# A change to a kernel

A Trainium2 kernel in Tile. Each change is traced through the code before it is run; then its result is given, and at the end why.

## The inputs

From the reference program:

~~~python
D_MODEL = 1024
BATCH = 1
SEQ = 256
DEPTH = 2
N_A_LAYERS = DEPTH // 2
N_B_LAYERS = DEPTH - N_A_LAYERS
A_CHUNK = 128
A_GROUPS = 8
A_WIDTH = 2 * D_MODEL
A_GROUP_DIM = A_WIDTH // A_GROUPS
B_HEADS = 16
B_HEAD_DIM = D_MODEL // B_HEADS
B_BLOCK = 256
B_TOPK = 3
B_QCHUNK = 32
N_EXPERTS = 64
TOP_K = 8
N_GROUPS = 8
TOPK_GROUPS = 4
EXPERT_DIM = 256
SHARED_DIM = 256
ROUTED_SCALE = 2.5
MOE_ROW_BLOCK = 128
RMS_EPS = 1e-6
LN_EPS = 1e-5
NEG_INF = -1e30
DEPTH_2 = 4
N_MIXERS = 3
BLOCK = 128
ROPE_THETA = 10000.0
NORM_EPS = 1e-6
A_HEADS = 8
A_HEAD_DIM = D_MODEL // (2 * A_HEADS)
A_V_DIM = 2 * A_HEAD_DIM
A_IN = 4 * A_HEADS * A_HEAD_DIM + A_HEADS * A_V_DIM
B_HEAD_DIM_2 = D_MODEL // B_HEADS
B_IN = 3 * B_HEADS * B_HEAD_DIM_2
C_HEADS = 16
C_KV_HEADS = 2
C_GROUP = C_HEADS // C_KV_HEADS
C_HEAD_DIM = 64
WINDOW = 128
C_IN = (C_HEADS + 2 * C_KV_HEADS) * C_HEAD_DIM
ROPE_DIM = 64
FFN_HIDDEN = -(-8 * D_MODEL // (3 * 256)) * 256
N_A = (DEPTH_2 + 2) // 3
def setup_inputs(seed=0):
    out = dict(first_inputs(seed))
    for name, value in second_inputs(seed + 1).items():
        if name != "x":
            out[name + "_2"] = value
    return out
def setup_inputs(seed=0):
    import zlib
    import numpy as np
    out = dict(_drawn_inputs(seed))
    spreads = {}
    factors = {'norm_mix': 6.261,
     'a_b_in': 4.754,
     'a_ln_g': 8.0,
     'a_ln_b': 8.0,
     'a_b_s': 5.034,
     'kv_norm': 8.0,
     'kv_ada_b': 2.694,
     'c_sinks_2': 4.524,
     'norm_ffn': 5.451,
     'moe_bias': 4.111}
    for name, (base, spread) in spreads.items():
        noise = np.random.default_rng([zlib.crc32(name.encode()), seed]).standard_normal(out[name].shape)
        drawn = base * np.exp(spread * noise) if base else spread * noise
        out[name] = __import__('jax').numpy.asarray(drawn.astype(out[name].dtype))
    for name, factor in factors.items():
        out[name] = (out[name] * factor).astype(out[name].dtype)
    return out
~~~

## The kernel

This version passes the check below. Parts that the changes do not touch are left out, as marked.

~~~python
# ... lines 1 to 5 stand in the diff
from numpy import float32 as np_f32
F32 = mybir.dt.float32
F32R = mybir.dt.float32r
BF16 = mybir.dt.bfloat16
I32 = mybir.dt.int32
AF = mybir.ActivationFunctionType
OP = mybir.AluOpType
AX = mybir.AxisListType
D = 1024
S = 256
NE = 64
RMS_EPS = 1e-6
# ... lines 18 to 27 stand in the diff
DENSE = 2
CLASSES = [(128, 10), (64, 20), (32, 32)]
CAPS = [S] * DENSE + [c for c, n in CLASSES for _ in range(n)]
def place_order():
# ... lines 32 to 37 left out
    return [x for _, _, x in sorted(out)]
class Net:
    def __init__(self, ctx, tc, ins, out, taps=None, upto=None):
        self.tc, self.nc, self.i, self.out = tc, tc.nc, ins, out
        self.upto = upto
# ... lines 43 to 49 stand in the diff
    def phase(self, tags, banks, small=False):
        self.stack.close()
        self.ps = self.stack.enter_context(self.tc.tile_pool(name="ps", bufs=1, space=bass.MemoryType.PSUM,
                                                             reuse_waits="tile"))
        self.banks = banks
        self.pp = self.stack.enter_context(self.tc.tile_pool(name="pp", bufs=1, reuse_waits="tile"))
        self.rp = self.stack.enter_context(self.tc.tile_pool(name="rp", bufs=1, reuse_waits="tile")) if small else None
        self.tags = tags
        self.nload = 0
    def T(self, tag, shape, dt=F32):
        return self.pp.tile([128] + list(shape), dt, name=tag, tag=tag, bufs=self.tags[tag])
    def ts(self, n, p=128, dt=F32):
        return self.sm.tile([p, n], dt, name="sm", tag="sm", padded_shape=[128, 8])
    def col(self):
        return self.colp.tile([128, 8], F32, name="col", tag="col")
    def pw(self, tag, shape=(512,)):
        return self.ps.tile([128] + list(shape), F32, name=tag, tag=tag, bufs=self.banks[tag])
    def consts(self):
        nc, c = self.nc, self.cst
        it = self.T("a1", [128], I32)
        nc.gpsimd.iota(it, pattern=[[1, 128]], base=0, channel_multiplier=-1)
        self.ident = c.tile([128, 128], F32, name="ident")
        nc.vector.tensor_scalar(self.ident, it, 0.0, None, op0=OP.is_equal)
        self.gt = c.tile([128, 128], F32, name="gt")
        nc.vector.tensor_scalar(self.gt, it, 0.0, None, op0=OP.is_gt)
        self.le = c.tile([128, 128], F32, name="le")
        nc.vector.tensor_scalar(self.le, it, 0.0, None, op0=OP.is_le)
# ... lines 77 to 83 left out
        nc.gpsimd.iota(self.io, pattern=[[1, S]], base=0, channel_multiplier=0,
# ... lines 85 to 88 left out
        self.mhalf = c.tile([128, 2], F32, name="mhalf")
# ... lines 90 to 98 stand in the diff
        for j, src in enumerate(srcs):
            self.nc.sync.dma_start(t if len(srcs) == 1 else t[:, j], src)
        return t
    def parts(self, f, h, l):
        self.nc.scalar.copy(h, f)
        self.nc.vector.tensor_sub(l, f, h.bitcast(F32))
# ... lines 105 to 111 stand in the diff
        self.nc.gpsimd.dma_start(t, src.rearrange("(p k) -> p k", k=8))
        return t
    def bc(self, src, n):
        return bass.AP(tensor=src.tensor, offset=src.offset, ap=[[0, 128], [1, n]])
    def row(self, tag, src, n):
        t = self.T(tag, [n])
        self.nc.gpsimd.dma_start(t, self.bc(src, n))
        return t
    def rstd(self, srcs, n, eps):
        nc = self.nc
        ss = self.ts(len(srcs))
        for j, s in enumerate(srcs):
            junk = self.T("j", [s.shape[1]], BF16)
            nc.scalar.activation(junk, s, AF.Square, scale=1.0 / math.sqrt(n), accum_out=ss[:, j:j + 1])
        r, a = self.ts(1), self.ts(1)
        if len(srcs) == 2:
            nc.vector.tensor_scalar(a, ss[:, 0:1], ss[:, 1:2], eps, op0=OP.add, op1=OP.add)
        else:
            nc.vector.tensor_scalar(a, ss, eps, None, op0=OP.add)
        nc.gpsimd.tensor_tensor(r, a, self.mhalf[:, 0:1], op=OP.pow)
        return r
    def norm_row(self, x):
        r = self.rstd([x], D, RMS_EPS)
        xn = self.T("kx", [D])
        self.nc.vector.tensor_scalar(xn, x, r, None, op0=OP.mult)
        return xn
# ... lines 138 to 150 left out
    def to_T(self, xn, *mods):
        h = [(self.T("h4", [8, 128], F32R), self.T("h4", [8, 128], F32R)) for _ in mods]
        for n, ks, f in self.rows_to(xn, mods, lambda n, ks: self.T("n2", [4, 128])):
            self.parts(f, h[n][0][:, ks], h[n][1][:, ks])
        return h
    def to_full(self, xn, g, sh):
        hf = self.T("a8", [8, S])
# ... lines 158 to 166 left out
    def units_of(self, w, c0, n):
        wv = w.rearrange("(p k) n -> p k n", k=8)
        kn = 2048 // n
        return [self.load(wv[:, kn * j:kn * j + kn, c0:c0 + n], [kn, n]) for j in range(8 // kn)]
    def proj_rows(self, h, units, n, tag="A"):
        ws = [self.split(u) for u in units]
        kn = 8 // len(units)
        ps = [self.pw(tag), self.pw(tag)]
        for t in range(2):
            for k in range(8):
                hw, lw = ws[k // kn]
                if len(hw.shape) == 4:
                    wk = hw[:, :, k % kn, :], lw[:, :, k % kn, :]
                    o = ps[t][:, 0:n].rearrange("p (a b) -> p a b", a=2)
                else:
                    wk = hw[:, k % kn, :], lw[:, k % kn, :]
                    o = ps[t][:, 0:n]
                self.mm3(o, (h[t][0][:, k], h[t][1][:, k]), wk, k == 0, k == 7)
# ... lines 185 to 203 stand in the diff
        nc = self.nc
# ... lines 205 to 207 left out
        nc.scalar.activation(sc, cc, AF.Silu)
        self.crep = self.cst.tile([128, 8, 32], F32, name="crep")
        nc.vector.tensor_copy(self.crep, sc[:, :, None].to_broadcast([128, 8, 32]))
    def ada_steps(self, w, b, n, kind, res):
        nc = self.nc
        st = {}
        def unit(half, j):
# ... lines 215 to 222 left out
            c0 = n * D + half * 512
# ... lines 224 to 227 left out
                nc.tensor.matmul(st["ps"][32 * g:32 * g + 32], self.crep[:, 4 * j + g], t[:, g],
                                 start=j == 0, stop=j == 1)
# ... lines 230 to 232 left out
            nc.vector.tensor_copy(row, st["ps"])
# ... lines 234 to 252 left out
        self.wT = self.T("wT", [8, 128])
# ... lines 254 to 273 left out
        st = self.sm.tile([128, 2, 4, 6], F32, name="bst", tag="bst", bufs=1)
# ... lines 275 to 324 left out
        it = [(tuple((yh[:, m], yl[:, m]) for m in range(2)), self.out_unit(i["a_w_out"][0], u))
              for u, (yh, yl) in enumerate(y)]
        accs = self.accs()
# ... lines 328 to 333 left out
        for half in range(2):
# ... lines 335 to 338 left out
    def swiglu_full(self, hf, wg, wu, wd, out):
        nc = self.nc
        a = self.T("n2", [2, S])
        for m in range(2):
            ps = self.pw("G", (2, S))
            ms = slice(128 * m, 128 * m + 128)
            for q, w in enumerate((wg, wu)):
                for k in range(8):
                    nc.tensor.matmul(ps[:, q], w[:, k, ms], hf[:, k], start=k == 0, stop=k == 7)
            nc.scalar.activation(a[:, m], ps[:, 0], AF.Silu)
            nc.vector.tensor_mul(a[:, m], a[:, m], ps[:, 1])
        for t in range(2):
            for half in range(2):
                cs = slice(512 * half, 512 * half + 512)
                ps = self.pw("Y")
                for m in range(2):
                    nc.tensor.matmul(ps, a[:, m, 128 * t:128 * t + 128], wd[:, m, cs], start=m == 0, stop=m == 1)
                out(t, cs, ps)
# ... lines 357 to 359 left out
        rt = {}
# ... lines 361 to 364 left out
        ps = self.pw("X", (8, NE))
# ... lines 366 to 424 left out
        nc.vector.tensor_reduce(s2, wt, axis=AX.X, op=OP.add)
# ... lines 426 to 429 left out
        wk = rp.tile([128, 2, NE], F32, name="wk", tag="wk")
        pt = self.pw("X", (4, 128))
# ... lines 432 to 436 left out
        pr = self.pw("X", (8, NE))
# ... lines 438 to 442 left out
        pp = self.pw("X", (8, NE))
# ... lines 444 to 457 left out
        wo = rp.tile([128, 2, NE], F32, name="wo", tag="wo")
# ... lines 459 to 485 left out
    def expert_w(self, li, e):
        i = self.i
        def one(w, kk):
            src = w[li, bass.ds(e, 1)]
            return src.rearrange("o (p k) n -> p (o k) n", k=8) if kk == 8 else \
                src.rearrange("o (m p) n -> p (o m) n", p=128)
        return (lambda: self.load(one(i["moe_w_gate"], 8), [8, 256]),
                lambda: self.load(one(i["moe_w_up"], 8), [8, 256]),
# ... lines 494 to 502 stand in the diff
        n = len(groups) * 128
        P = self.T("n2", [2, S], F32R)
        for b, (r0, cap) in enumerate(groups):
            m = 128 // cap
# ... lines 507 to 511 left out
        xg = self.T("xg", [8, S])
        for k in range(0, 8, 2):
            ps = self.pw("X", (2, S))
            for kk in range(2):
                for t in range(2):
                    for q, x in enumerate((xh, xl)):
                        nc.tensor.matmul(ps[:, kk, 0:n], x[:, t, bass.ds(k + kk, 128, step=8)], P[:, t, 0:n],
                                         start=t == 0 and q == 0, stop=t == 1 and q == 1)
# ... lines 520 to 526 stand in the diff
        w = [self.expert_w(li, self.rank_id(r0 + j)) for j in range(m)]
# ... lines 528 to 534 left out
        tw = self.ts(4)
# ... lines 536 to 540 left out
        pt = self.T("a1", [S], F32R)
# ... lines 542 to 549 left out
        a = self.T("a1", [256])
        nc.scalar.activation(a, gu[:, 0], AF.Silu)
        nc.vector.tensor_mul(a, a, gu[:, 1])
        pT = self.pw("C", (4, 128))
        for f in range(2):
# ... lines 555 to 561 stand in the diff
            for f in range(2):
# ... lines 563 to 571 stand in the diff
                ps = self.pw("Y")
# ... lines 573 to 579 stand in the diff
        nc.vector.memset(self.low8, 1.0)
        nc.gpsimd.affine_select(self.low8, self.low8, pattern=[[1, 8], [-1, 8]], compare_op=OP.is_gt, fill=0.0,
# ... lines 582 to 584 left out
        while j < NE:
            n = j
            while n < NE and CAPS[n] == CAPS[j]:
# ... lines 588 to 590 left out
        p = self.pw("X", (8, NE))
# ... lines 592 to 611 stand in the diff
        nl = len(late)
        done = 0
        for n, x in enumerate(order):
# ... lines 615 to 637 stand in the diff
            e = nc.sync.value_load(rt["oid"][0:1, 0, bass.ds(j, 1)], min_val=0, max_val=NE - 1)
            r = nc.vector.value_load(rt["oid"][0:1, 1, bass.ds(j, 1)], min_val=0, max_val=NE - 1)
# ... lines 640 to 646 stand in the diff
        nc.vector.tensor_copy(self.ib, self.ident)
        self.mc = c.tile([128, 128], BF16, name="mc")
        nc.vector.memset(self.mc, 0.0)
        nc.gpsimd.affine_select(self.mc, self.mc, pattern=[[-1, 128]], compare_op=OP.is_ge, fill=NEG,
                                base=0, channel_multiplier=1)
        self.mw = c.tile([128, 128], BF16, name="mw")
        nc.vector.memset(self.mw, 0.0)
        nc.gpsimd.affine_select(self.mw, self.mw, pattern=[[1, 128]], compare_op=OP.is_gt, fill=NEG,
                                base=0, channel_multiplier=-1)
        z = c.tile([128, 3, 128], F32, name="mstk")
        nc.vector.memset(z, -1.0)
        for b in (0, 2):
# ... lines 659 to 664 stand in the diff
        nc.gpsimd.dma_start(pi, self.i["positions_2"][0].rearrange("(t p) -> p t", p=128))
        pf = c.tile([128, 2], F32, name="posf")
        nc.vector.tensor_copy(pf, pi)
        inv = self.T("a1", [32])
# ... lines 669 to 676 left out
        for off, add in ((0.25, math.pi / 2), (0.0, 0.0)):
# ... lines 678 to 690 left out
        self.rope = c.tile([128, 2, 2, 2, 64], F32, name="rope")
# ... lines 692 to 707 left out
        ps = self.pw("C", (4, 128))
# ... lines 709 to 711 left out
    def rows(self, ps, t, rope, s):
# ... lines 713 to 715 left out
        else:
            self.nc.scalar.activation(r, ps[t], AF.Copy, scale=1.0 if s else 0.125)
        return self.rows_T(r, 4)
    def k_T(self, ps, rope):
        k = self.T("kx", [4, S])
# ... lines 721 to 743 stand in the diff
            nc.tensor.matmul(ps[:, 0], self.ib, self.mc, start=False, stop=False, skip_group_check=True)
# ... lines 745 to 747 left out
            pss.append(ps)
# ... lines 749 to 753 left out
        n2 = nm.rearrange("p (a b) -> p a b", b=2)
# ... lines 755 to 759 left out
        for a in range(2):
            nc.scalar.activation(sm[:, a, 0], pss[a][:, 0], AF.Exp, bias=nm[:, 2 * a:2 * a + 1],
                                 accum_out=su[:, 2 * a:2 * a + 1])
            nc.scalar.activation(sm[:, a, 1:3], pss[a][:, 1:3], AF.Exp, bias=nm[:, 2 * a + 1:2 * a + 2],
                                 accum_out=su[:, 2 * a + 1:2 * a + 2])
# ... lines 765 to 773 left out
        ps = self.pw("C", (4, 128))
# ... lines 775 to 788 left out
    def softmax_pair(self, c, kT, vs, win, out, sink=None):
        nc = self.nc
        sm = self.T("sm", [2, 3, 128])
        su = self.softmax(c, kT, win, sm, sink)
        rs = self.ts(4)
        nc.vector.reciprocal(rs, su)
        for a in range(2):
            nc.vector.tensor_scalar(sm[:, a, 0], sm[:, a, 0], rs[:, 2 * a:2 * a + 1], None, op0=OP.mult)
# ... lines 797 to 809 stand in the diff
            nc.tensor.matmul(ps[:, 2], kT[:, 128:256], q[:, 128:256], start=False, stop=False, skip_group_check=True)
            z = ps[:, 0:3]
            le = self.T("sm", [2, 3, 128])
# ... lines 813 to 819 stand in the diff
            st.append((ps, fl, z, l))
        yield
        for ps, fl, z, l in st:
# ... lines 823 to 826 left out
            p = self.T("pt", [3, 128])
            nc.scalar.activation(p, z, AF.Exp)
            for b in (0, 2):
# ... lines 830 to 836 stand in the diff
        sm = self.T("sm", [2, 3, 128])
        su = self.softmax(c, kT, False, sm)
        rs, f = self.ts(4), self.ts(2)
        nc.vector.reciprocal(rs, su)
        nc.vector.scalar_tensor_tensor(f, rs[:, 2:4], lam, su[:, 0:2], op0=OP.mult, op1=OP.mult)
        nc.vector.scalar_tensor_tensor(sm[:, 0, 0], sm[:, 1, 0], f[:, 0:1], sm[:, 0, 0], op0=OP.mult, op1=OP.add)
# ... lines 843 to 849 stand in the diff
        nc.tensor.matmul(o[:, 1], p[:, 2], v[:, 1], start=False, stop=True)
        ss, a, r = self.ts(2), self.ts(2), self.ts(2)
        on = self.T("a1", [2, 128])
        for t in range(2):
            nc.scalar.activation(on[:, t], o[:, t], AF.Square, scale=rs[:, t:t + 1], accum_out=ss[:, t:t + 1])
        nc.vector.tensor_scalar(a, ss, 1.0 / 128.0, RMS_EPS, op0=OP.mult, op1=OP.add)
        nc.gpsimd.tensor_tensor(r, a, self.mhalf, op=OP.pow)
        nc.vector.tensor_mul(r, r, rs[:, 0:2])
        for t in range(2):
            nc.vector.tensor_scalar(on[:, t], o[:, t], r[:, t:t + 1], None, op0=OP.mult)
        yield
# ... lines 861 to 895 stand in the diff
        return o[n // 2][0][:, n % 2], o[n // 2][1][:, n % 2]
# ... lines 897 to 903 stand in the diff
        return lambda a, t: v[:, t, 64 * a:64 * a + 64]
# ... lines 905 to 939 stand in the diff
        for t in range(2):
            nc.scalar.copy(v[:, t], ps[t][:, 128:256])
            r, d = self.T("a1", [128]), self.T("a1", [2, 2, 64])
            self.do_rope(ps[t][:, 0:128], 2, 1, t, r)
            nc.vector.tensor_copy(d, r.rearrange("p (h d) -> p h d", d=64)[:, :, None].to_broadcast([128, 2, 2, 64]))
# ... lines 945 to 956 stand in the diff
        nu = i["ffn_w_gate_2"].shape[2] // 256
        wg = i["ffn_w_gate_2"][li].rearrange("(p k) n -> p k n", k=8)
        wu = i["ffn_w_up_2"][li].rearrange("(p k) n -> p k n", k=8)
        accs, pend = None, []
        for u in range(nu):
# ... lines 962 to 983 stand in the diff
        r = self.rstd(accs[t], D, RMS_EPS)
        for half in range(2):
            cs = slice(512 * half, 512 * half + 512)
# ... lines 987 to 1010 stand in the diff
            if li < 3:
                g = self.colload(ng[li + 1, 0])
# ... lines 1013 to 1021 stand in the diff
        for t in range(2):
            self.nc.sync.dma_start(self.out[0, 128 * t:128 * t + 128], self.x[t])
    def start(self):
        self.x = [self.cst.tile([128, D], F32, name=f"x{t}") for t in range(2)]
        for t in range(2):
            self.nc.sync.dma_start(self.x[t], self.i["x"][0, 128 * t:128 * t + 128])
    def run(self):
# ... lines 1029 to 1034 left out
        R = [[{} for _ in range(6)] for _ in range(2)]
        K = [{}, {}]
        def steps(li, *ns):
            return [f for n in ns for f in self.ada_steps(i["ada_w"][li], i["ada_b"][li], n, kinds[n], R[li][n])]
        xn = [self.norm_row(x) for x in self.x]
# ... lines 1040 to 1044 left out
        def fill():
            for f in todo[0:2]:
                f()
            del todo[0:2]
# ... lines 1049 to 1053 left out
        accs = self.gmlp(h, fill)
        rest()
        xn = []
        for t in range(2):
            self.add_gated(accs, R[0][2]["v"], t)
        if self.upto == "gmlp":
            return self.store()
        self.phase(MOE_TAGS, BANKSX, small=True)
        self.moe_consts()
# ... lines 1063 to 1073 stand in the diff
        gq = self.gain(self.colload(i["norm_mix"][1]), R[1][1]["v"])
        h = [self.to_T(self.norm_row(x), (gk, K[0]["v"]), (gq, R[1][0]["v"])) for x in self.x]
        accs = self.moba([a[0] for a in h], [a[1] for a in h], fill)
# ... lines 1077 to 1081 left out
        self.phase(MOE_TAGS, BANKSX, small=True)
        xn = [self.norm_row(x) for x in self.x]
        g = self.gain(self.colload(i["norm_ffn"][1]), R[1][4]["v"])
# ... lines 1085 to 1098 stand in the diff
        n = Net(ctx, tc, ins, out, taps, upto)
# ... lines 1100 to 1106 left out
def kernel(**inputs):
# ... lines 1108 to 1111 left out
    arrays, ins = {}, {}
    for name in _INS:
        a = np.ascontiguousarray(inputs[name])
        arrays[f"in_{name}_dram"] = a
        ins[name] = nc.dram_tensor(f"in_{name}_dram", a.shape, mybir.dt.from_np(a.dtype), kind="ExternalInput").ap()
# ... lines 1117 to 1121 left out
~~~

## The check

Each version is built for the chip and then run in the instruction-level simulator with its race detector on. The run must end, and the outputs must be finite and agree with the reference within bounds. A version can fail by a data race, a semaphore race, a deadlock, NaN or inf, wrong values, a read of memory that it has not written, or a refusal by the build. The simulator fills memory that was never written with NaN and refuses most reads of bytes that still belong to an earlier tile. Tile gives a tile its slot at its first write; tiles of one tag take their slots in the order in which the code first writes them, while other ready work may be reordered; a deadlock over slots is found when the kernel is built.

## Change 1, to the kernel above

~~~diff
--- before.py
+++ after.py
@@ -1,5 +1,5 @@
 import math
-from contextlib import ExitStack
+from contextlib import ExitStack, nullcontext
 import concourse.bass as bass
 import concourse.tile as tile
 from concourse import mybir
@@ -18,10 +18,14 @@
 LN_EPS = 1e-5
 NEG = -1e30
 RINGN = 3
-GMLP_TAGS = dict(z8=2, wT=1, uu=2, h4=4, ob=16, kx=5, gr=1, n2=5, j=1, a1=2, ar=1, hw=3, lw=3)
-MOBA_TAGS = dict(h4=8, ob=8, qz=1, kx=3, v=2, gr=1, n2=4, ro=2, sm=2, pt=4, j=1, a1=4, ar=1, hw=3, lw=3)
-TAGS2 = dict(h4=4, ob=8, qz=1, kx=4, v=2, gr=1, n2=4, ro=2, sm=2, pt=4, j=1, a1=4, hw=4, lw=4)
-MOE_TAGS = dict(a8=1, xg=2, x8=2, y8=1, kx=2, gr=1, y4=4, n2=4, a1=6, r2=5, ar=1, j=1)
+ORDER = [('k', 0, 0), ('q', 0, 0), ('v', 0, 1), ('k', 1, 2), ('q', 1, 2), ('v', 1, 2)]
+MORDER = [('k', 0, 0), ('q', 0, 0), ('v', 0, 1), ('k', 1, 2), ('q', 1, 2), ('v', 1, 2)]
+WSTEPS = 2
+R2 = 7
+GMLP_TAGS = dict(z8=2, wT=1, uu=2, h4=4, ob=16, kx=4, gr=1, n2=5, j=1, a1=2, ar=1, hw=3, lw=3)
+MOBA_TAGS = dict(qz=2, h4=8, ob=8, kx=3, v=2, gr=1, n2=4, ro=2, sm=2, pt=4, j=1, a1=4, ar=1, hw=3, lw=3)
+TAGS2 = dict(qz=2, h4=4, ob=8, kx=3, v=2, gr=1, n2=4, ro=2, sm=2, pt=3, j=1, a1=4, hw=4, lw=4)
+MOE_TAGS = dict(a8=1, xg=2, x8=2, kx=4, gr=1, n2=4, a1=6, r2=R2, vv=3, ar=1, j=1)
 BANKS1 = dict(A=3, B=2, C=2, E=1)
 BANKS2 = dict(A=4, B=2, C=2)
 BANKSX = dict(G=2, X=2, C=1, Y=2, E=1)
@@ -43,7 +47,7 @@
         e = ctx.enter_context
         self.cst = e(tc.tile_pool(name="cst", bufs=1))
         self.ring = e(tc.tile_pool(name="ring", bufs=RINGN))
-        self.sm = e(tc.tile_pool(name="sm", bufs=24))
+        self.sm = e(tc.tile_pool(name="sm", bufs=34))
         self.colp = e(tc.tile_pool(name="colp", bufs=14))
         self.stack = ExitStack()
         ctx.callback(self.stack.close)
@@ -90,9 +94,10 @@
         nc.vector.memset(self.mhalf, -0.5)
     def load(self, srcs, shape):
         srcs = srcs if isinstance(srcs, list) else [srcs]
-        n = RINGN + self.tags.get("r2", 0)
+        r = self.tags.get("r2", 0)
+        n = RINGN + r
         self.nload += 1
-        if "r2" in self.tags and self.nload % n % 2 == 0:
+        if (self.nload * r) // n > (self.nload - 1) * r // n:
             t = self.T("r2", shape)
         else:
             t = self.ring.tile([128] + list(shape), F32, name="w", tag="w")
@@ -105,7 +110,9 @@
     def split(self, w):
         h = self.T("hw", list(w.shape[1:]), F32R)
         l = self.T("lw", list(w.shape[1:]), F32R)
-        self.parts(w, h, l)
+        n = w.shape[1] // min(2, w.shape[1])
+        for a in range(0, w.shape[1], n):
+            self.parts(w[:, a:a + n], h[:, a:a + n], l[:, a:a + n])
         return h, l
     def colload(self, src):
         t = self.col()
@@ -185,19 +192,21 @@
         return ps
     def out_unit(self, w, u):
         return self.load(w.rearrange("(m p) n -> p m n", p=128)[:, 2 * u:2 * u + 2], [2, D])
-    def acc_units(self, accs, items, first, last):
+    def acc_units(self, accs, items, first, last, hold=None):
         nc = self.nc
         items = [(a, self.split(u)) for a, u in items]
+        ins = None
         for t in range(2):
             tk = slice(t * 128, t * 128 + 128)
             for n, (a, w) in enumerate(items):
-                for m in range(2):
-                    st = first and n == 0 and m == 0
-                    sp = last and n == len(items) - 1 and m == 1
-                    for (x, y, s0, s1) in ((0, 0, st, False), (0, 1, False, False), (1, 0, False, sp)):
-                        for half in range(2):
-                            nc.tensor.matmul(accs[t][half], a[m][x][:, tk],
-                                             w[y][:, m, half * 512:half * 512 + 512], start=s0, stop=s1)
+                with self.tc.issue_after(ins) if t and n == hold else nullcontext():
+                    for m in range(2):
+                        st = first and n == 0 and m == 0
+                        sp = last and n == len(items) - 1 and m == 1
+                        for (x, y, s0, s1) in ((0, 0, st, False), (0, 1, False, False), (1, 0, False, sp)):
+                            for half in range(2):
+                                ins = nc.tensor.matmul(accs[t][half], a[m][x][:, tk],
+                                                       w[y][:, m, half * 512:half * 512 + 512], start=s0, stop=s1).ins
     def accs(self):
         return [[self.pw("A"), self.pw("A")], [self.pw("A"), self.pw("E" if "E" in self.banks else "A")]]
     def ada_init(self):
@@ -494,9 +503,15 @@
                 lambda: self.load(one(i["moe_w_down"], 2), [2, 1024]))
     def rank_id(self, r):
         return self.nc.sync.value_load(self.rt["ids"][0:1, r:r + 1], min_val=0, max_val=NE - 1)
-    def add_weighted(self, y, wcol):
+    def add_weighted(self, gate, wcol=None):
+        nc = self.nc
         def out(t, cs, ps):
-            self.nc.vector.scalar_tensor_tensor(y[:, t, cs], ps, wcol(t), y[:, t, cs], op0=OP.mult, op1=OP.add)
+            v = self.T("vv", [512])
+            if wcol:
+                nc.vector.scalar_tensor_tensor(v, ps, wcol(t), gate["v"][:, cs], op0=OP.mult, op1=OP.mult)
+            else:
+                nc.vector.tensor_mul(v, ps, gate["v"][:, cs])
+            nc.vector.tensor_add(self.x[t][:, cs], self.x[t][:, cs], v)
         return out
     def gather(self, groups, xh, xl, gm, sh):
         nc, rt = self.nc, self.rt
@@ -520,7 +535,7 @@
                 nc.scalar.activation(xg[:, k + kk, 0:n], ps[:, kk, 0:n], AF.Identity,
                                      scale=gm[:, k + kk:k + kk + 1], bias=sh[:, k + kk:k + kk + 1])
         return P, xg
-    def group(self, li, b, r0, cap, P, xg, y):
+    def group(self, li, b, r0, cap, P, xg, gate):
         nc, rt = self.nc, self.rt
         m = 128 // cap
         s0 = 128 * b
@@ -555,7 +570,7 @@
             nc.tensor.transpose(pT[:, f], a[:, 128 * f:128 * f + 128], self.ident)
         aT = self.T("a1", [2, 128])
         nc.vector.tensor_copy(aT, pT[:, 0:2])
-        yh, yl = self.T("y4", [1024], F32R), self.T("y4", [1024], F32R)
+        yh, yl = self.T("kx", [1024], F32R), self.T("kx", [1024], F32R)
         for half in range(2):
             cs = slice(512 * half, 512 * half + 512)
             py = self.pw("Y")
@@ -563,9 +578,9 @@
                 for j in range(m):
                     js = slice(j * cap, j * cap + cap)
                     nc.tensor.matmul(py[js], aT[:, f, js], wd[j][:, f, cs], start=f == 0, stop=f == 1)
-            nc.scalar.activation(yh[:, cs], py, AF.Copy, scale=tw[:, 3:4])
-            nc.vector.scalar_tensor_tensor(yl[:, cs], py, tw[:, 3:4], yh[:, cs].bitcast(F32),
-                                           op0=OP.mult, op1=OP.subtract)
+            v = self.T("vv", [512])
+            nc.vector.scalar_tensor_tensor(v, py, tw[:, 3:4], gate["v"][:, cs], op0=OP.mult, op1=OP.mult)
+            self.parts(v, yh[:, cs], yl[:, cs])
         for t in range(2):
             for half in range(2):
                 cs = slice(512 * half, 512 * half + 512)
@@ -573,7 +588,7 @@
                 tk = slice(t * 128, t * 128 + 128)
                 nc.tensor.matmul(ps, pt[:, tk], yh[:, cs], start=True, stop=False)
                 nc.tensor.matmul(ps, pt[:, tk], yl[:, cs], start=False, stop=True)
-                nc.vector.tensor_add(y[:, t, cs], y[:, t, cs], ps)
+                nc.vector.tensor_add(self.x[t][:, cs], self.x[t][:, cs], ps)
     def moe_consts(self):
         nc, c = self.nc, self.cst
         self.low8 = c.tile([128, 8, 8], F32, name="low8")
@@ -592,20 +607,22 @@
         nc.tensor.matmul(p[0:NE, 0, 0:1], self.caps[0:1, 0:NE], self.ones[0:1, 0:1], start=True, stop=True)
         self.capc = c.tile([NE, 1], F32, name="capc")
         nc.vector.tensor_copy(self.capc, p[0:NE, 0, 0:1])
-    def moe(self, li, xn, g, sh, gate, early=(), late=()):
+    def moe(self, li, xn, g, sh, gate, gates, early=(), late=(), aside=lambda: None):
         nc, i = self.nc, self.i
         hf = self.to_full(xn, g, sh)
         self.rt = rt = self.route(hf, li)
         xh, xl = self.T("x8", [2, D], F32R), self.T("x8", [2, D], F32R)
         for t in range(2):
             self.parts(xn[t], xh[:, t], xl[:, t])
-        y = self.T("y8", [2, D])
-        for f in early:
+        for f in gates:
             f()
         self.swiglu_full(hf, self.load(i["sh_w_gate"][li].rearrange("(p k) n -> p k n", k=8), [8, 256]),
                          self.load(i["sh_w_up"][li].rearrange("(p k) n -> p k n", k=8), [8, 256]),
                          self.load(i["sh_w_down"][li].rearrange("(m p) n -> p m n", p=128), [2, D]),
-                         lambda t, cs, ps: nc.scalar.copy(y[:, t, cs], ps))
+                         self.add_weighted(gate))
+        for f in early:
+            f()
+        aside()
         order = place_order()
         part = [x[1:] for x in order if x[0] == "part"]
         late = list(late)
@@ -615,23 +632,16 @@
             if x[0] == "full":
                 r = x[1]
                 w = [f() for f in self.expert_w(li, self.rank_id(r))]
-                self.swiglu_full(hf, *w, self.add_weighted(y, lambda t, r=r: rt["w"][:, t, r:r + 1]))
+                self.swiglu_full(hf, *w, self.add_weighted(gate, lambda t, r=r: rt["w"][:, t, r:r + 1]))
             else:
                 if done % 2 == 0:
                     P, xg = self.gather(part[done:done + 2], xh, xl, g, sh)
-                self.group(li, done % 2, x[1], x[2], P, xg, y)
+                self.group(li, done % 2, x[1], x[2], P, xg, gate)
                 done += 1
             while late and (nl - len(late)) * len(order) < (n + 1) * nl:
                 late.pop(0)()
-            if n == len(order) // 2:
-                self.overflow(li, hf, y)
-        for t in range(2):
-            for half in range(2):
-                cs = slice(512 * half, 512 * half + 512)
-                z = self.T("n2", [512])
-                nc.vector.tensor_mul(z, y[:, t, cs], gate["v"][:, cs])
-                nc.vector.tensor_add(self.x[t][:, cs], self.x[t][:, cs], z)
-    def overflow(self, li, hf, y):
+        self.overflow(li, hf, gate)
+    def overflow(self, li, hf, gate):
         nc, tc, rt = self.nc, self.tc, self.rt
         n = nc.values_load(rt["nov"][0:1, 0:1], min_val=0, max_val=NE)
         with tc.For_i(0, n, 1) as j:
@@ -640,7 +650,7 @@
             wc = self.ts(2)
             nc.vector.tensor_copy(wc, rt["wo"][:, :, bass.ds(r, 1)].rearrange("p t o -> p (t o)"))
             w = [f() for f in self.expert_w(li, e)]
-            self.swiglu_full(hf, *w, self.add_weighted(y, lambda t: wc[:, t:t + 1]))
+            self.swiglu_full(hf, *w, self.add_weighted(gate, lambda t: wc[:, t:t + 1]))
     def attn_consts(self):
         nc, c = self.nc, self.cst
         self.ib = c.tile([128, 128], BF16, name="ib")
@@ -659,6 +669,36 @@
             nc.gpsimd.affine_select(z[:, b], z[:, b], pattern=[[1, 128]], compare_op=OP.is_gt, fill=0.0,
                                     base=0, channel_multiplier=-1)
         self.mstk = z
+    def attn_tiles(self):
+        self.qz = [self.T("qz", [2, 4, S]) for _ in range(2)]
+        for a in range(2):
+            for qz in self.qz:
+                for b in range(2):
+                    self.nc.gpsimd.memset(qz[64 * a:64 * a + 64, 1 - a, 2 * b:2 * b + 2], 0.0)
+    def second_consts(self):
+        nc, i, c = self.nc, self.i, self.cst
+        self.attn_consts()
+        self.rope_tables()
+        self.lam, self.sg = [], []
+        for inst, layer in ((0, 0), (1, 3)):
+            li = 0.8 - 0.6 * math.exp(-0.3 * layer)
+            lp = self.row("a1", i["a_lambda_2"][inst], 256)
+            s = self.ts(2)
+            l4 = lp.rearrange("p (a b d) -> p a b d", a=2, b=2)
+            pr = self.T("a1", [2, 64])
+            nc.vector.tensor_tensor(pr, l4[:, :, 0], l4[:, :, 1], op=OP.mult)
+            nc.vector.tensor_reduce(s, pr, axis=AX.X, op=OP.add)
+            nc.scalar.activation(s, s, AF.Exp)
+            lam = c.tile([128, 1], F32, name=f"lam{inst}")
+            nc.vector.tensor_sub(lam, s[:, 1:2], s[:, 0:1])
+            nc.vector.tensor_scalar(lam, lam, -li, None, op0=OP.add)
+            sg = c.tile([128, 1], F32, name=f"sg{inst}")
+            nc.gpsimd.dma_start(sg, i["a_subln_2"][inst].rearrange("(p o) -> p o", o=1))
+            nc.vector.tensor_scalar(sg, sg, 1.0 - li, None, op0=OP.mult)
+            self.lam.append(lam)
+            self.sg.append(sg)
+        self.sk = c.tile([128, 16], F32, name="sinks")
+        nc.gpsimd.dma_start(self.sk, self.bc(i["c_sinks_2"][0], 16))
     def rope_tables(self):
         nc, c = self.nc, self.cst
         pi = c.tile([128, 2], I32, name="posi")
@@ -721,23 +761,20 @@
         for t in range(2):
             self.nc.scalar.copy(k[:, :, 128 * t:128 * t + 128], self.rows(ps, t, rope, 1))
         return k
-    def q_T(self, ps, rope):
+    def q_T(self, ps, rope, g):
         nc = self.nc
         for t in range(2):
             p = self.rows(ps, t, rope, 0)
             for a in range(2):
                 hs = slice(64 * a, 64 * a + 64)
                 eng = nc.scalar.copy if a else nc.vector.tensor_copy
-                eng(self.qz[hs, a, :, 128 * t:128 * t + 128], p[hs])
-    def attn_tiles(self):
-        self.qz = self.T("qz", [2, 4, S])
-        self.nc.gpsimd.memset(self.qz, 0.0)
+                eng(self.qz[g][hs, a, :, 128 * t:128 * t + 128], p[hs])
     def softmax(self, c, kT, win, sm, sink=None):
         nc = self.nc
         pss = []
         for a in range(2):
             ps = self.pw("B", (4, 128))
-            q = self.qz[:, a, c]
+            q = self.qz[c // 4][:, a, c % 4]
             nc.tensor.matmul(ps[:, 0], q[:, 0:128], kT[:, 0:128], start=True, stop=False, skip_group_check=True)
             nc.tensor.matmul(ps[:, 1:3].rearrange("p b k -> p (b k)"), q[:, 128:256], kT, start=False, stop=False,
                              skip_group_check=True)
@@ -797,13 +834,13 @@
             nc.vector.tensor_scalar(sm[:, a, 1:3], sm[:, a, 1:3], rs[:, 2 * a + 1:2 * a + 2], None, op0=OP.mult)
         yield
         pts = [self.pT(sm[:, a]) for a in range(2)]
-        yield
+        yield c // 4
         self.parts(self.pv_pair(pts, vs), *out)
     def stick_pair(self, c, kT, vs, out):
         nc = self.nc
         st, pts = [], []
         for a in range(2):
-            q = self.qz[:, a, c]
+            q = self.qz[c // 4][:, a, c % 4]
             ps = self.pw("B", (4, 128))
             fl = ps[:, 0:2].rearrange("p b q -> p (b q)")
             nc.tensor.matmul(fl, kT[:, 0:128], q, start=True, stop=False, skip_group_check=True)
@@ -813,7 +850,8 @@
             l, e = le[:, 0], le[:, 1]
             nc.vector.tensor_scalar(l, z, 0.0, None, op0=OP.max)
             nc.vector.scalar_tensor_tensor(e, l, -2.0, z, op0=OP.mult, op1=OP.add)
-            nc.scalar.activation(e, e, AF.Exp)
+            with self.tc.issue_after(self.tables):
+                nc.scalar.activation(e, e, AF.Exp)
             nc.scalar.activation(e, e, AF.Ln, bias=1.0)
             nc.vector.tensor_add(l, l, e)
             nc.vector.tensor_mul(l, l, self.mstk)
@@ -830,7 +868,7 @@
                 nc.gpsimd.affine_select(p[:, b], p[:, b], pattern=[[1, 128]], compare_op=OP.is_gt, fill=0.0,
                                         base=0, channel_multiplier=-1)
             pts.append(p)
-        yield
+        yield c // 4
         self.parts(self.pv_pair(pts, vs), *out)
     def diff_head(self, c, kT, v, lam, sg, out):
         nc = self.nc
@@ -843,7 +881,7 @@
         nc.vector.scalar_tensor_tensor(sm[:, 0, 1:3], sm[:, 1, 1:3], f[:, 1:2], sm[:, 0, 1:3], op0=OP.mult, op1=OP.add)
         yield
         p = self.pT(sm[:, 0])
-        yield
+        yield c // 4
         o = self.pw("C", (4, 128))
         nc.tensor.matmul(o[:, 0], p[:, 0], v[:, 0], start=True, stop=True)
         nc.tensor.matmul(o[:, 1], p[:, 1], v[:, 0], start=True, stop=False)
@@ -861,35 +899,45 @@
         q = self.rows_T(on.rearrange("p t e -> p (t e)"), 2).rearrange("p t e -> p (t e)")
         nc.scalar.activation(out[0], q, AF.Copy, scale=sg)
         nc.vector.scalar_tensor_tensor(out[1], q, sg, out[0].bitcast(F32), op0=OP.mult, op1=OP.subtract)
-    def stages(self, cores, n):
+    def stages(self, n, ready=2):
         for _ in range(n):
             if self.coming:
-                self.under.append(self.coming.pop(0)())
-            for g in list(self.under):
-                if next(g, self) is self:
-                    self.under.remove(g)
-    def attend(self, wq, q0, hq, wk, k0, hk, wv, v0, hv, wo, rope, core, fill=lambda: None):
+                self.under.append([self.coming.pop(0)(), None])
+            for e in list(self.under):
+                if e[1] is not None and e[1] >= ready:
+                    continue
+                with self.tc.high_priority(offset=500):
+                    e[1] = next(e[0], self)
+                if e[1] is self:
+                    self.under.remove(e)
+    def attend(self, wq, q0, hq, wk, k0, hk, wv, v0, hv, wo, rope, core, order=ORDER, fill=lambda: None):
         nc = self.nc
         o = [(self.T("ob", [2, S], F32R), self.T("ob", [2, S], F32R)) for _ in range(4)]
         self.under, self.coming = [], []
-        step = lambda n: self.stages(None, n)
-        for g in range(2):
-            kT = self.k_T(self.proj_rows(hk, self.units_of(wk, k0 + 512 * g, 512), 512), rope)
-            if g:
-                step(2)
+        ready = 0
+        kT = [None, None]
+        v = [self.T("v", [2, 512]) for _ in range(2)]
+        for what, g, steps in order:
+            c0 = 512 * g
+            if what == "k":
+                ps = self.proj_rows(hk, self.units_of(wk, k0 + c0, 512), 512)
+                self.stages(steps, ready)
+                kT[g] = self.k_T(ps, rope)
+            elif what == "q":
+                ps = self.proj_rows(hq, self.units_of(wq, q0 + c0, 512), 512)
+                self.stages(steps, ready)
+                self.q_T(ps, rope, g)
+                self.coming += [lambda c=c, g=g, n=4 * g + c: core(
+                    n, kT[g][:, c], v[g][:, :, 128 * c:128 * c + 128], self.of_chunk(o, n)) for c in range(4)]
+            else:
+                ps = self.proj_rows(hv, self.units_of(wv, v0 + c0, 512), 512)
+                self.stages(steps, ready)
+                for t in range(2):
+                    nc.scalar.copy(v[g][:, t], ps[t])
+                ready = g + 1
             fill()
-            self.q_T(self.proj_rows(hq, self.units_of(wq, q0 + 512 * g, 512), 512), rope)
-            v = self.T("v", [2, 512])
-            self.coming += [lambda c=c, kT=kT, v=v, n=4 * g + c: core(
-                c, kT[:, c], v[:, :, 128 * c:128 * c + 128], self.of_chunk(o, n)) for c in range(4)]
-            step(1 if g == 0 else 2)
-            fill()
-            ps = self.proj_rows(hv, self.units_of(wv, v0 + 512 * g, 512), 512)
-            for t in range(2):
-                nc.scalar.copy(v[:, t], ps[t])
-            step(1)
-            fill()
-        step(9)
+        while self.under or self.coming:
+            self.stages(1)
         return self.attn_out(o, wo)
     @staticmethod
     def of_chunk(o, n):
@@ -897,7 +945,7 @@
     def attn_out(self, o, wo):
         accs = self.accs()
         it = [(tuple(self.of_chunk(o, 2 * u + m) for m in range(2)), self.out_unit(wo, u)) for u in range(4)]
-        self.acc_units(accs, it, True, True)
+        self.acc_units(accs, it, True, True, max(4 - self.tags["hw"], 0))
         return accs
     @staticmethod
     def of_pair(v):
@@ -905,35 +953,21 @@
     def moba(self, hk, hq, fill):
         i = self.i
         return self.attend(i["b_w_q"][0], 0, hq, i["kv_w_k"], 0, hk, i["kv_w_v"], 0, hk, i["b_w_o"][0], False,
-                           lambda c, k, v, o: self.softmax_pair(c, k, self.of_pair(v), False, o), fill)
+                           lambda c, k, v, o: self.softmax_pair(c, k, self.of_pair(v), False, o), MORDER, fill)
     def stick(self, h):
         w = self.i["b_w_in_2"][0]
+        with self.tc.issue_after(self.silu):
+            self.tables = self.nc.scalar.preload_act_table_set("natural_log_exp_and_others").ins
         return self.attend(w, 0, h, w, 1024, h, w, 2048, h, self.i["b_w_out_2"][0], False,
                            lambda c, k, v, o: self.stick_pair(c, k, self.of_pair(v), o))
-    def diff(self, h, inst, layer):
-        nc, i = self.nc, self.i
+    def diff(self, h, inst):
+        i = self.i
         w = i["a_w_in_2"][inst]
-        li = 0.8 - 0.6 * math.exp(-0.3 * layer)
-        lp = self.row("a1", i["a_lambda_2"][inst], 256)
-        s = self.ts(2)
-        l4 = lp.rearrange("p (a b d) -> p a b d", a=2, b=2)
-        pr = self.T("a1", [2, 64])
-        nc.vector.tensor_tensor(pr, l4[:, :, 0], l4[:, :, 1], op=OP.mult)
-        nc.vector.tensor_reduce(s, pr, axis=AX.X, op=OP.add)
-        nc.scalar.activation(s, s, AF.Exp)
-        lam = self.cst.tile([128, 1], F32, name=f"lam{inst}")
-        nc.vector.tensor_sub(lam, s[:, 0:1], s[:, 1:2])
-        nc.vector.tensor_scalar(lam, lam, li, -1.0, op0=OP.add, op1=OP.mult)
-        sg = self.cst.tile([128, 1], F32, name=f"sg{inst}")
-        nc.gpsimd.dma_start(sg, i["a_subln_2"][inst].rearrange("(p o) -> p o", o=1))
-        nc.vector.tensor_scalar(sg, sg, 1.0 - li, None, op0=OP.mult)
         return self.attend(w, 0, h, w, 1024, h, w, 2048, h, i["a_w_out_2"][inst], True,
-                           lambda c, k, v, o: self.diff_head(c, k, v, lam, sg, o))
+                           lambda c, k, v, o: self.diff_head(c, k, v, self.lam[inst], self.sg[inst], o))
     def window(self, h):
         nc, i = self.nc, self.i
         w = i["c_w_in_2"][0]
-        sk = self.cst.tile([128, 16], F32, name="sinks")
-        nc.gpsimd.dma_start(sk, self.bc(i["c_sinks_2"][0], 16))
         o = [(self.T("ob", [2, S], F32R), self.T("ob", [2, S], F32R)) for _ in range(4)]
         ps = self.proj_rows(h, self.units_of(w, 1024, 256), 256)
         v, kT = self.T("v", [2, 128]), self.T("kx", [2, S])
@@ -945,12 +979,14 @@
             nc.scalar.copy(kT[:, :, 128 * t:128 * t + 128], self.rows_T(d.rearrange("p h e d -> p (h e d)"), 2))
         self.under, self.coming = [], []
         for g in range(2):
-            self.q_T(self.proj_rows(h, self.units_of(w, 512 * g, 512), 512), True)
-            self.coming += [lambda c=c, g=g, n=4 * g + c: self.softmax_pair(
-                c, kT[:, g], lambda a, t: v[:, t, 64 * g:64 * g + 64], True, self.of_chunk(o, n), sk[:, 2 * n:2 * n + 2])
+            self.q_T(self.proj_rows(h, self.units_of(w, 512 * g, 512), 512), True, g)
+            self.coming += [lambda g=g, n=4 * g + c: self.softmax_pair(
+                n, kT[:, g], lambda a, t: v[:, t, 64 * g:64 * g + 64], True, self.of_chunk(o, n),
+                self.sk[:, 2 * n:2 * n + 2])
                 for c in range(4)]
-            self.stages(None, 4)
-        self.stages(None, 4)
+            self.stages(WSTEPS if g == 0 else 4)
+        while self.under or self.coming:
+            self.stages(1)
         return self.attn_out(o, i["c_w_out_2"][0])
     def ffn(self, h, li):
         nc, i = self.nc, self.i
@@ -962,22 +998,25 @@
             cs = slice(256 * u, 256 * u + 256)
             un = [self.load([wg[:, 4 * j:4 * j + 4, cs], wu[:, 4 * j:4 * j + 4, cs]], [2, 4, 256]) for j in range(2)]
             ps = self.proj_rows(h, un, 512, "B" if u else "A")
+            acts = []
+            for t in range(2):
+                s = self.T("a1", [256])
+                self.silu = nc.scalar.activation(s, ps[t][:, 0:256], AF.Silu).ins
+                nc.vector.tensor_mul(s, s, ps[t][:, 256:512])
+                acts.append(s)
+            if u == 1:
+                accs = self.accs()
+            if pend and u < nu - 2:
+                self.acc_units(accs, [pend.pop(0)], u == 1, False)
             ah, al = self.T("ob", [2, S], F32R), self.T("ob", [2, S], F32R)
             pt = self.pw("C", (2, 2, 128))
             for t in range(2):
-                s = self.T("a1", [256])
-                nc.scalar.activation(s, ps[t][:, 0:256], AF.Silu)
-                nc.vector.tensor_mul(s, s, ps[t][:, 256:512])
                 for m in range(2):
-                    nc.tensor.transpose(pt[:, t, m], s[:, 128 * m:128 * m + 128], self.ident)
+                    nc.tensor.transpose(pt[:, t, m], acts[t][:, 128 * m:128 * m + 128], self.ident)
                 tk = slice(128 * t, 128 * t + 128)
                 self.parts(pt[:, t], ah[:, :, tk], al[:, :, tk])
-            if u == 1:
-                accs = self.accs()
-            if pend and u < nu - 1:
-                self.acc_units(accs, [pend.pop(0)], u == 1, False)
             pend.append((tuple((ah[:, m], al[:, m]) for m in range(2)), self.out_unit(i["ffn_w_down_2"][li], u)))
-        self.acc_units(accs, pend, False, True)
+        self.acc_units(accs, pend, False, True, 0)
         return accs
     def add_normed(self, accs, g, t):
         nc = self.nc
@@ -987,24 +1026,23 @@
             y = self.T("n2", [512])
             nc.vector.scalar_tensor_tensor(y, accs[t][half], r, g[:, cs], op0=OP.mult, op1=OP.mult)
             nc.vector.tensor_add(self.x[t][:, cs], self.x[t][:, cs], y)
-    def second(self):
+    def second(self, h):
         ng = self.i["norm_gains_2"]
-        g = self.colload(ng[0, 0])
-        h = [self.to_T(self.norm_row(x), (g, None))[0] for x in self.x]
         for li in range(4):
             kind, inst = li % 3, li // 3
             gr = self.row("gr", ng[li, 1], D)
             g = self.colload(ng[li, 2])
             if kind == 0:
-                accs = self.diff(h, inst, li)
+                accs = self.diff(h, inst)
             elif kind == 1:
                 accs = self.stick(h)
             else:
                 accs = self.window(h)
             h = []
             for t in range(2):
-                self.add_normed(accs, gr, t)
-                h += self.to_T(self.norm_row(self.x[t]), (g, None))
+                with self.tc.high_priority(offset=500):
+                    self.add_normed(accs, gr, t)
+                    h += self.to_T(self.norm_row(self.x[t]), (g, None))
             if self.upto == f"sa{li}":
                 return
             gr = self.row("gr", ng[li, 3], D)
@@ -1013,9 +1051,10 @@
             accs = self.ffn(h, li)
             h = []
             for t in range(2):
-                self.add_normed(accs, gr, t)
-                if li < 3:
-                    h += self.to_T(self.norm_row(self.x[t]), (g, None))
+                with self.tc.high_priority(offset=500):
+                    self.add_normed(accs, gr, t)
+                    if li < 3:
+                        h += self.to_T(self.norm_row(self.x[t]), (g, None))
             if self.upto == f"sf{li}":
                 return
     def store(self):
@@ -1063,11 +1102,10 @@
         xn = [self.norm_row(x) for x in self.x]
         g = self.gain(self.colload(i["norm_ffn"][0]), R[0][4]["v"])
         kv = [f for n in (1, 0) for f in self.ada_steps(i["kv_ada_w"], i["kv_ada_b"], n, "col", K[n])]
-        self.moe(0, xn, g, R[0][3]["v"], R[0][5], steps(1, 1, 0) + kv, steps(0, 5))
+        self.moe(0, xn, g, R[0][3]["v"], R[0][5], steps(0, 5), steps(1, 1, 0) + kv, (), self.second_consts)
         if self.upto == "moe0":
             return self.store()
         self.phase(MOBA_TAGS, BANKS1)
-        self.attn_consts()
         self.attn_tiles()
         todo += steps(1, 2, 4, 3)
         gk = self.gain(self.colload(i["kv_norm"]), K[1]["v"])
@@ -1085,14 +1123,27 @@
         self.moe(1, xn, g, R[1][3]["v"], R[1][5], steps(1, 5))
         self.phase(TAGS2, BANKS2)
         self.attn_tiles()
+        g = self.colload(i["norm_gains_2"][0, 0])
         gf = self.row("gr", i["final_norm"], D)
-        for t in range(2):
-            xn = self.norm_row(self.x[t])
-            nc.vector.tensor_mul(self.x[t], xn, gf)
+        h = []
+        for t in range(2):
+            q = self.T("kx", [D])
+            nc.vector.tensor_mul(q, self.x[t], gf)
+            r = self.rstd([self.x[t]], D, RMS_EPS)
+            ss, a, r2 = self.ts(1), self.ts(1), self.ts(1)
+            junk = self.T("j", [D], BF16)
+            nc.scalar.activation(junk, q, AF.Square, scale=1.0 / math.sqrt(D), accum_out=ss)
+            nc.vector.tensor_mul(a, r, r)
+            nc.vector.tensor_scalar(a, a, ss, RMS_EPS, op0=OP.mult, op1=OP.add)
+            nc.gpsimd.tensor_tensor(r2, a, self.mhalf[:, 0:1], op=OP.pow)
+            nc.vector.tensor_mul(r2, r2, r)
+            xn = self.T("kx", [D])
+            nc.vector.tensor_scalar(xn, q, r2, None, op0=OP.mult)
+            h += self.to_T(xn, (g, None))
+            nc.scalar.activation(self.x[t], q, AF.Copy, scale=r)
         if self.upto == "fin":
             return self.store()
-        self.rope_tables()
-        self.second()
+        self.second(h)
         self.store()
 def build(tc, ins, out, taps=None, upto=None):
     with ExitStack() as ctx:
~~~

### Trace

1. Hunks in order.
- Imports: `nullcontext`.
- Constants: `ORDER`, `MORDER`, `WSTEPS`, `R2`; tags `kx`, `qz`, `pt`, `r2`, `vv` change, `y8` and `y4` go.
- `sm` pool 24 to 34.
- `load`: new choice between `r2` and ring.
- `split`: two pieces.
- `acc_units`: `hold`, `issue_after`.
- `add_weighted`, `group`, `moe`, `overflow`: accumulate gated values into `self.x` instead of `y`; gate steps first; overflow last; `aside`.
- `attn_tiles`: two `qz` tiles, half memsets.
- `second_consts`: constants moved into MoE 0.
- `q_T`: writes `qz[g]`; `softmax`, `stick_pair`: index `qz[c // 4]`.
- `stages`, `attend`: new order with a `ready` gate and high priority.
- `stick`: table preload. `diff`, `window`: constants prebuilt.
- `ffn`: accumulation earlier, last three units together.
- `second`, `run`: the final norm is fused with the first pre-norm.

2. `load`. In MoE r=7, n=10. Trip 1: 7//10=0 against 0, ring. Trip 2: 14//10=1 against 0, `r2`. Trip 10: 7 against 6, `r2`. Seven of ten go to `r2`, matching 7 and 3 slots. Elsewhere r=0, so 0 > 0 is false and `self.T("r2")` is never reached. Sound.

3. `split`. For [4,512], n=2 and a=0,2. For [2,1024] and [2,4,256], n=1 and a=0,1. For [8,256], n=4. Every row is covered, and `parts` already took slices with a bitcast in `to_T`.

4. `acc_units`. Can `ins` be None when used? The context needs `t` true, so t=0 has set it. With `hold=0` in `TAGS2`, token 1 follows all of token 0; four items need four `hw`, and `hw=4`. In MOBA `hw=3`, so the fourth split needs a slot that token 1's use of item 0 releases. There `hold` is 1, so token 1 item 0 carries no edge and touches different banks (`accs[1]`); it can run before token 0 item 3. From n=1 the edge points at token 1's own item 0, already its predecessor in the bank. No cycle.

5. MoE arithmetic. The old result was x + gate·y. Now each term is gate·w·ps added to x. For `group`, v = py·tw·gate, split hi/lo, then scattered by `pt`; gate is indexed by column and was used over all 128 token partitions, so slot rows see the same values. `hf`, `xh`, `xl` come from `xn`, not from `self.x`, so updating x early does not disturb them. `scalar_tensor_tensor(v, ps, wcol(t), gate["v"]...)` has one PSUM tensor, legal on VectorE as the Trainium skill's PSUM page allows.

6. Is `gate["v"]` written first? `for f in gates: f()` precedes `swiglu_full`, and the calls pass `steps(0, 5)` and `steps(1, 5)` in that position. In `moe` 0 the former early list stays early and late is `()`. Closed by those calls.

7. MoE slots. `kx=4`: `xn` takes two until `parts`; each group then takes `yh`, `yl`, released after the last scatter. `vv=3` is used one at a time. `overflow` runs last; its loop body claims `vv` and loads as before.

8. `qz`. For a=0 the memset covers partitions 0-63 at index 1, for a=1 partitions 64-127 at index 0, with b spanning chunks 0-1 and 2-3. `q_T` writes partitions `hs` at index a for both t. All bytes are written before `softmax` reads `qz[g][:, a, c % 4]`, and the zero halves are never overwritten.

9. `attend` by hand.
- k0, q0: zero steps; q0 queues four cores.
- v0: one step, pair 0 stage 1; v[0] copied, ready=1.
- k1: two steps; pair 0 stage 2 yields 0, then 0 >= 1 is false and it finishes reading v[0], written. Pair 1 reaches stage 2, pair 2 stage 1.
- q1: pair 1 finishes, pair 2 stage 2, pair 3 stage 1; then pair 2 finishes and pair 3 reaches stage 2. `kT[1]` exists by then.
- v1: pair 3 finishes, pair 4 stages 1 and 2 (yields 1), pair 5 stage 1. Then v[1] is copied, ready=2.
- The while loop runs with ready=2 and never holds anyone.

No core reads `v[g]` before its copy is traced, and the loop ends. `diff_head` has a fourth stage whose yield is None, so it is not held either.

10. `pt=3` in `TAGS2`: a pair claims two; the next pair claims its two after the older pair's final stage is traced, since `under` is walked oldest first. `sm=2` and B=2 follow the same order. `kx=3`: two kT plus one. C tiles are not read across a yield: `o` is last read before `diff_head`'s final yield. `fill()` is called six times, as before, so E is free at a half boundary for `accs`.

11. `window`: the lambda binds g and n; chunk index n gives `qz[n // 4]` and `kT[:, g]`. Two stages then a second projection writes the other `qz` tile. Sinks come from `self.sk`.

12. `ffn`: nu=11. At u=1..8 one unit pops, so `first` is met at u=1. u=9 and u=10 leave pend at 3. `ob`: 6 of 8; `hw`: 3 of 4. Ring of 3: during u=9 w8 is held with two gate/up units; w9 takes a slot that a split unit freed. At u=10, w8 and w9 are held and un10a, un10b, w10 pass in turn through the third slot. Would this lock? Under strict rotation w9 would wait for w8, whose split follows un10 in tag `hw`. The slots come from a free pool rather than a rotation, so the third slot serves; this is tight but advances. accs take four A after u=0's two have been read by Silu and multiply.

13. Final norm. q = x·gf; r is rstd(x); ss is mean(q²). a = r²·ss + eps, r2 = a^-0.5, then r2·r, so xn = q·r·r2, the norm of q·r. `self.x` becomes q·r after its earlier reads. `kx`: q0, xn0, q1, then xn1 reuses q0's slot after the x copy. Correct. Lambda: s1 − s0 − li equals the old −(s0 − s1 + li).

14. `self.silu` is set in ffn 0 before `stick` at li=1, and `self.tables` before `stick_pair`. Edges run Silu, preload, Exp, all on ScalarE, forward. What the preload call builds to is not shown.

15. `rope_tables` and `attn_consts` now run with `MOE_TAGS`. Printed lines use only cst tiles and `a1`, which that dictionary has; `second_consts` adds `a1` and `ts`. Lines 669-676, 678-690 and 692-707 are left out, so any other tag there is unseen. Readers of `rope`, `lam`, `sg`, `sk` come later.

16. Space: MOBA gains 8 KiB of `qz`, GMLP loses 4 KiB, `TAGS2` gains about 2.5 KiB, MoE about 6 KiB. Part of the total is hidden, so no sum can be formed.

17. Weighing: no printed line gives a fault. Remaining risks are a build refusal from a hidden tag or space, and the ring at ffn's tail. The riskiest new access is `pv_pair` reading `v[g]` after the reordered projection; `if e[1] is not None and e[1] >= ready: continue`, with `ready = g + 1` after the copies, closes it. The forecast is a pass.

Verdict before the run: it passes the check (chance of passing: 77 in 100).

### Result

The version passed the check.

## Why change 1 passed

A near version deadlocked:

~~~text
DeadlockException: Deadlock detected!
Tile pt_7368 (needed by I-7369, InstTensorCopy from kernel.py::815) is waiting for a slot of tag 'pt' (without tag= or offset=, a tile's tag is its name) of pool 'pp' (bufs=4); all of that tag's slots are held by pt_7179, pt_7185, pt_7219, pt_7225.
Tile C_7404 (needed by I-7405, InstMatmult from kernel.py::813) is waiting for a slot of tag 'C' (without tag= or offset=, a tile's tag is its name) of pool 'ps' (bufs=2); all of that tag's slots are held by C_7364, C_7370.
[cut]
~~~

From that version to this one (the hunks that bear on the fault; 3 others are left out):

~~~diff
--- before.py
+++ after.py
@@ -20,5 +20,5 @@
 RINGN = 3
 ORDER = [('k', 0, 0), ('q', 0, 0), ('v', 0, 1), ('k', 1, 2), ('q', 1, 2), ('v', 1, 2)]
-MORDER = [('k', 0, 0), ('q', 0, 0), ('k', 1, 1), ('q', 1, 2), ('v', 0, 2), ('v', 1, 2)]
+MORDER = [('k', 0, 0), ('q', 0, 0), ('v', 0, 1), ('k', 1, 2), ('q', 1, 2), ('v', 1, 2)]
 WSTEPS = 2
 R2 = 7
@@ -945,5 +946,5 @@
         accs = self.accs()
         it = [(tuple(self.of_chunk(o, 2 * u + m) for m in range(2)), self.out_unit(wo, u)) for u in range(4)]
-        self.acc_units(accs, it, True, True, 0)
+        self.acc_units(accs, it, True, True, max(4 - self.tags["hw"], 0))
         return accs
     @staticmethod
~~~

The easiest place to break is slot order in `attend` under `MOBA_TAGS`, where `pt=4`, with `C=2` from `BANKS1`. The keeping line is `MORDER`, with `('v', 0, 1)` third. `ready` becomes 1 before the k1 stages, so pair 0's `yield c // 4` gives 0, `0 >= 1` is false, and it finishes in the next step. Each later pair claims its `pt` tiles after the older pair's release has been traced.

The near version put v0 after k1 and q1. `ready` stays 0 through the v0 stages. Pair 0 and then pair 1 stop after `pT`, holding two `pt` tiles each, and in the v0 stages pair 2 makes its own. The message fits: `pt_7368` waits on four held slots with `bufs=4`, a count that only `MOBA_TAGS` gives. `C_7404` waits behind `C_7364` and `C_7370`, likely pair 2's transposes awaiting the copy. The holders' release lies in `pv_pair`, traced later and likely needing `C` itself.

The deciding rule is from the check's text: tiles of one tag are first written in code order. The old `acc_units(..., 0)` with four items and `hw=3` would, by the code, close a second cycle; not run separately.

On a chip. No chip run of this version is shown, and a pass in the simulator leaves that open.

The trace in hindsight. Steps 9 and 10 decided it: the recount of `ORDER`, which equals `MORDER`, gives the same stages, and the gate skips no pair: pair 4 yields 1 in the last v1 step, with two `pt`, and `ready` is 2 at the next step. Step 4 closed the other slot risk: hold is 4 − 3 = 1 under `MOBA_TAGS`. Step 17 named the `v[g]` read as the riskiest access, while the near run broke on `pt` and `C` slots; step 10 counted `pt=3` for `TAGS2` and left `pt=4` of `MOBA_TAGS` uncounted. Steps 15 and 16 and the `E` bank in step 10 rested partly on left-out lines, and step 14 left open what the preload call builds to. The result settles the preload call, the tags in `second_consts`, the space, and the ring at ffn's tail for this build.

To carry over. When a software pipeline gains a gate that parks a stage, count the slots each parked stage holds, for every order table and tag dictionary, up to the point where the gate opens. Do the same when a forced issue order sits above a tag with fewer slots than items.
